# A change to a kernel

A Trainium2 kernel in raw Bass. Each change is traced through the code before it is run; then its result is given, and at the end why.

## The inputs

From the reference program:

~~~python
D_MODEL = 1024
BATCH = 1
SEQ = 512
DEPTH = 2
D_MIX = D_MODEL
D_FF = 4 * D_MODEL
NORM_EPS = 1e-5
SHORT_CONV = 4
ATT_HEAD_DIM = 64
ATT_Q_HEADS = (D_MIX // 2) // ATT_HEAD_DIM
ATT_KV_HEADS = ATT_Q_HEADS // 4
ATT_WINDOW = 128
ROPE_THETA = 500000.0
ROPE_DIM = ATT_HEAD_DIM // 4
ML_HEADS = 4
ML_V_DIM = (D_MIX // 2) // ML_HEADS
ML_QK_DIM = ML_V_DIM // 2
ML_CHUNK = 128
ML_NORM_EPS = 1e-6
SSM_HEAD_DIM = 64
SSM_HEADS = (D_MIX // 2) // SSM_HEAD_DIM
SSM_GROUPS = 2
SSM_STATE = 128
SSM_CHUNK = 128
RW_HEAD_DIM = 64
RW_HEADS = (D_MIX // 2) // RW_HEAD_DIM
RW_DECAY_LORA = 64
RW_AAA_LORA = 64
RW_GATE_LORA = 128
RW_LN_EPS = 64e-5
N_EVEN = (DEPTH + 1) // 2
N_ODD = DEPTH // 2
ATT_Q_W = ATT_Q_HEADS * ATT_HEAD_DIM
ATT_KV_W = ATT_KV_HEADS * ATT_HEAD_DIM
ML_QK_W = ML_HEADS * ML_QK_DIM
ML_V_W = ML_HEADS * ML_V_DIM
EVEN_IN = ATT_Q_W + 2 * ATT_KV_W + 2 * ML_QK_W + 2 * ML_V_W + 2 * ML_HEADS
EVEN_OUT = ATT_Q_W + ML_V_W
SSM_INNER = SSM_HEADS * SSM_HEAD_DIM
~~~

The reference program's inputs, by name, type and shape:

~~~text
x: float32 [1, 512, 1024]
mix_norm: float32 [2, 1024]
mlp_norm: float32 [2, 1024]
w_up: float32 [2, 1024, 4096]
w_down: float32 [2, 4096, 1024]
e_w_in: float32 [1, 1024, 2312]
e_w_out: float32 [1, 1024, 1024]
att_sinks: float32 [1, 8]
ml_conv_w: float32 [1, 4, 512]
ml_conv_b: float32 [1, 512]
ml_i_bias: float32 [1, 4]
ml_f_bias: float32 [1, 4]
ml_norm: float32 [1, 512]
o_w_in: float32 [1, 1024, 3336]
o_w_out: float32 [1, 1024, 1024]
ssm_conv_w: float32 [1, 4, 1024]
ssm_conv_b: float32 [1, 1024]
ssm_dt_bias: float32 [1, 8]
ssm_a_log: float32 [1, 8]
ssm_d: float32 [1, 8]
ssm_norm: float32 [1, 512]
rw_mu: float32 [1, 1792]
rw_w0: float32 [1, 512]
rw_w2: float32 [1, 64, 512]
rw_a0: float32 [1, 512]
rw_a2: float32 [1, 64, 512]
rw_g2: float32 [1, 128, 512]
rw_k_k: float32 [1, 512]
rw_k_a: float32 [1, 512]
rw_r_k: float32 [1, 8, 64]
rw_ln_w: float32 [1, 512]
rw_ln_b: float32 [1, 512]
final_norm: float32 [1024]
~~~

## The kernel

This version passes the check below. Parts that the changes do not touch are left out, as marked.

~~~python
from contextlib import ExitStack
import numpy as np
import concourse.bass as bass
from concourse import mybir
F32 = mybir.dt.float32
F32R = mybir.dt.float32r
ALU = mybir.AluOpType
ACT = mybir.ActivationFunctionType
AX = mybir.AxisListType
P = 128
T = 512
NT = T // P
D = 1024
KT = D // P
# ... lines 15 to 27 left out
def _const_columns():
# ... lines 29 to 39 left out
    dup = np.zeros((P, 2, P), np.float32)
    for g in range(2):
        for m in range(P):
            dup[64 * g + m % 64, g, m] = 1.0
    k = np.arange(2 * P)[None, :]
    band = np.where((k > _row) & (k <= _row + P), 0.0, NEG)
# ... lines 46 to 57 stand in the diff
    reset[:, ::P] = 0.0
    odd = [
        ("pairs", pairs),
        ("four", np.concatenate([_col < _row, _row < _col, _row <= _col, _row <= _col], 1)),
        ("reset", reset),
        ("heads", np.stack([_i // 64 == 0, _i // 64 == 1], 1)),
        ("to_head", np.concatenate([np.arange(8)[None, :] == 2 * f + _row // 64 for f in range(4)], 1)),
# ... lines 65 to 68 left out
    at, out = 0, {}
# ... lines 70 to 73 left out
MAIN_COLS, EVEN_COLS = _const_columns()
MAIN_AT, MAIN_W = _offsets(MAIN_COLS)
EVEN_AT, EVEN_W = _offsets(EVEN_COLS)
STACK_A = [("mix_norm", 16), ("mlp_norm", 16), ("final_norm", 8), ("ml_conv_w", 16), ("ml_conv_b", 4),
           ("ssm_conv_w", 32), ("ssm_conv_b", 8)]
STACK_B = [("rw_mu", 14), ("rw_w0", 4), ("rw_a0", 4), ("rw_k_k", 4), ("rw_k_a", 4), ("rw_r_k", 4)]
ROWS = [("att_sinks", 8), ("ml_i_bias", 4), ("ml_f_bias", 4), ("ssm_dt_bias", 8), ("ssm_a_log", 8), ("ssm_d", 8),
        ("ml_norm", 512), ("ssm_norm", 512), ("rw_ln_w", 512), ("rw_ln_b", 512)]
def _starts(spec):
    at, out = 0, {}
# ... lines 84 to 87 left out
A_AT, A_N = _starts(STACK_A)
B_AT, B_N = _starts(STACK_B)
# ... lines 90 to 96 left out
RW_ORDER = [12, 13] + list(range(4, 8)) + list(range(4)) + list(range(8, 12))
ODD_SLOTS = ([(O_DT, ("f", "dt"))] + [(O_XBC + P * j, ("xbc", j)) for j in range(8)]
             + [(O_Z + P * j, ("f", "z", j)) for j in range(4)] + [(O_RW + P * j, ("rw", j)) for j in RW_ORDER])
# ... lines 100 to 105 stand in the diff
            yield "soft", 0
        if j == 6:
            yield "cum", 0
            yield "rope", 4
# ... lines 110 to 145 left out
    after = {14: ("ssd_front", 0), 16: ("ssd_back", 0), 17: ("ssd_front", 1), 19: ("ssd_back", 1),
             20: ("ssd_front", 2), 22: ("ssd_back", 2), 23: ("ssd_front", 3), 25: ("ssd_back", 3)}
# ... lines 148 to 188 left out
STAGE_AT = 13056
ARENA = STAGE_AT + 2 * P
class Plan:
    def __init__(self):
        self.turns = [0] * NBANK
        self.at = {}
        self.next = 0
    def put(self, *key, bank=None, times=1):
        if bank is None:
            bank = self.next
            self.next = (self.next + 1) % NBANK
        assert key not in self.at, key
        self.at[key] = (bank, self.turns[bank])
        self.turns[bank] += times
def make_plan():
# ... lines 204 to 215 stand in the diff
                if kind == "slot":
# ... lines 217 to 224 stand in the diff
                elif kind == "att_turn":
                    put("turn", item[1], 0)
# ... lines 227 to 301 left out
def trunk(nc, dram, out):
    PLAN = make_plan()
    with ExitStack() as ctx:
        def sb(name, width):
            return ctx.enter_context(nc.sbuf_tensor(name, [P, width], F32))
        def sem(name):
            return ctx.enter_context(nc.semaphore(name))
        def cut(tile, at, *shape):
            n = int(np.prod(shape))
            v = tile[:, at:at + n]
            if len(shape) == 2:
                v = v.rearrange("p (a b) -> p a b", b=shape[1])
            if len(shape) == 3:
                v = v.rearrange("p (a b c) -> p a b c", b=shape[1], c=shape[2])
            return v
        ps = ctx.enter_context(nc.psum_tensor("ps", [P, NBANK, BANK], F32))
        h_t = sb("h", KT * T)
        y_t = sb("y_mix", KT * T)
# ... lines 320 to 324 left out
        main_t = sb("main", MAIN_W)
        cols_t = sb("cols", A_N + B_N)
# ... lines 327 to 329 left out
        with ExitStack() as inner:
            hn_hi = sbr(inner, "hn_hi", KT * T)[:, :].rearrange("p (k t) -> p k t", t=T)
            hn_lo = sbr(inner, "hn_lo", KT * T)[:, :].rearrange("p (k t) -> p k t", t=T)
# ... lines 333 to 337 left out
        rms_t = sb("rms", T)[:, :]
        relu_t = sb("relu", 2 * T)[:, :].rearrange("p (a t) -> p a t", a=2)
# ... lines 340 to 345 left out
        ident, ones, upper, blocks = const("ident"), const("ones"), const("upper"), const("blocks")
        eps = const("eps")
        def col_a(name, i):
            return cols_t[:, A_AT[name] + i:A_AT[name] + i + 1]
        def col_b(name, i):
            return cols_t[:, A_N + B_AT[name] + i:A_N + B_AT[name] + i + 1]
        def row(name, width):
            return rows_t[:, R_AT[name]:R_AT[name] + width]
        def over(ap, axis, n):
# ... lines 355 to 357 left out
            return v.to_broadcast(shape)
        def h8(ap):
            return ap.rearrange("p (c d) -> p c d", d=64)
        bank_full = [sem(f"bank_full{b}") for b in range(NBANK)]
        bank_free = [sem(f"bank_free{b}") for b in range(NBANK)]
# ... lines 363 to 369 stand in the diff
        stack_in = sem("stack_in")
        rows_in = sem("rows_in")
        lora_in = sem("lora_in")
        out_done = sem("out_done")
        dve_step = sem("dve_step")
        act_step = sem("act_step")
        stack_zero = sem("stack_zero")
        squared = sem("squared")
# ... lines 378 to 384 stand in the diff
            return ps[:, PLAN.at[key][0], :]
        def free(eng, *key):
            b, turn = PLAN.at[key]
            if turn:
                eng.wait_ge(bank_free[b], turn)
            return ps[:, b, :]
        def full(eng, *key):
            b, turn = PLAN.at[key]
            eng.wait_ge(bank_full[b], turn + 1)
            return ps[:, b, :]
        def drained(eng, *key):
            b, turn = PLAN.at[key]
            eng.wait_ge(bank_free[b], turn + 1)
        def full_sem(*key):
            return bank_full[PLAN.at[key][0]]
        def free_sem(*key):
            return bank_free[PLAN.at[key][0]]
        base = {}
        n_slots = 0
        for layer in range(2):
# ... lines 405 to 411 left out
        for layer in range(2):
# ... lines 413 to 425 left out
        even_t = take(EVEN_W)
        def even_const(name):
            at, w = EVEN_AT[name]
            return even_t[:, at:at + w]
        x_tok_in = rwkv_raw[:, 0:NT * D].rearrange("p (n d) -> p n d", n=NT)
# ... lines 431 to 433 left out
        f_tile = [cut(rwkv_raw, 2048, 2, T), cut(y_t, 3072, 2, T)]
        k_dup = take(2, P + T)
        v_dup = take(NT + 1, 2, P)
        conv_at = pos[0]
        conv_in = take(4, T + 3)
# ... lines 439 to 444 stand in the diff
        k_w = cut(arena, conv_at, NT, 256)
        w_ml = cut(late, 0, 4, 4, P)
        k_keep = cut(rwkv_raw, 0, 2, 512)
        dg = cut(arena, conv_at + 1024, 2, 4 * P)
        mtmp = cut(rwkv_raw, 3072, 2, 4 * P)
        qkw = cut(rwkv_raw, 2048, 2, 4 * P)
        n_sb = cut(rwkv_raw, 4096, 2, 2, 129 * 2)
# ... lines 452 to 454 left out
        def tiny(*shape):
            at = sm_at[0]
            sm_at[0] += int(np.prod(shape))
            assert sm_at[0] <= 640
            return cut(small, at, *shape)
        a_mx, a_nm, a_se, a_rs, a_es, a_l = (tiny(3, 4) for _ in range(6))
        fg, af, lf, li, gg, gmax, cmx, mx, marr, mm, dfa, dfb, wi_arg, em_arg = (tiny(NT, 4) for _ in range(14))
# ... lines 462 to 467 stand in the diff
        pos[0] = 0
        z_tok = take(NT, 512)
# ... lines 470 to 506 left out
        wa2 = lora[:, 0:512]
        g2 = lora[:, 512:1024]
# ... lines 509 to 526 left out
                 "kkraw inv_zero inv_filled omka_ready f_scaled x_out_right root_inverted sub_turned k_gained "
                 "kk_inverted tilde_kr o_gained y_ml_gated affine_made ml_normed affine_step").split()
        S = {n: sem(n) for n in names}
# ... lines 530 to 537 stand in the diff
                sp.dma_start(raw_w[:, n % RING], src).then_inc(w_full[n % RING], 16)
# ... lines 539 to 544 stand in the diff
                up = dram["w_up"][layer].rearrange("(k p) c -> p k c", p=P)
                down = dram["w_down"][layer].rearrange("(k p) c -> p k c", p=P)
                b0 = base["mlp", layer]
                with sp.Fori(0, 4) as i:
                    for s in range(16):
                        sp.wait_ge(w_cut, i * 16 + (b0 + s - RING + 1))
                        src = (up[:, :, bass.ds(i * (KT * SW) + s * SW, SW)] if s < 8 else
                               down[:, bass.ds(i * KT, KT), (s - 8) * SW:(s - 7) * SW])
                        sp.dma_start(raw_w[:, (b0 + s) % RING], src).then_inc(w_full[(b0 + s) % RING], 16)
            for t in range(NT):
                sp.wait_ge(S["x_out"], t + 1)
                sp.wait_ge(S["x_out_right"], t + 1)
                sp.dma_start(out[0, t * P:(t + 1) * P, :], arena[:, t * D:(t + 1) * D]).then_inc(out_done, 16)
            sp.wait_ge(out_done, 16 * NT)
        @block.gpsimd
        def _(pool):
# ... lines 561 to 563 left out
            for tile, spec, at in ((arena[:, STAGE_AT:STAGE_AT + P], STACK_A, A_AT),
                                   (arena[:, STAGE_AT + P:STAGE_AT + 2 * P], STACK_B, B_AT)):
                for name, n in spec:
                    a = dram[name]
                    axes = " ".join("abcd"[:len(a.shape)])
                    flat = a.rearrange(axes + " -> (" + axes + ")") if len(a.shape) > 1 else a
# ... lines 570 to 582 stand in the diff
            for layer in range(2):
                for n in range(base["in", layer], base["mlp", layer]):
                    pool.wait_ge(w_high, n + 1)
# ... lines 586 to 627 left out
        N_STACK = len(STACK_A) + len(STACK_B)
        stage_a, stage_b = arena[:, STAGE_AT:STAGE_AT + P], arena[:, STAGE_AT + P:STAGE_AT + 2 * P]
        @block.tensor
        def _(pe):
            mm = nc.tensor.matmul
            def close(ins, *key):
                ins.then_inc(full_sem(*key), 1)
            def turn(key, parts):
                o = free(pe, *key)
                for j, src in enumerate(parts):
                    ins = nc.tensor.transpose(o[:, j * P:(j + 1) * P], src, ident)
# ... lines 639 to 645 stand in the diff
                    o, (a_hi, a_lo), (b_hi, b_lo) = pairs(k)
                    mm(o, a_hi, b_hi, start=(k == 0), stop=False)
# ... lines 648 to 656 left out
            def operand_ready(phase):
                return lambda k: pe.wait_ge(normed, KT * phase + k + 1)
# ... lines 659 to 691 left out
            def even():
                dup = even_const("dup").rearrange("p (g m) -> p g m", g=2)
                turned = 0
                for item in even_front():
                    kind, u = item[0], item[1]
                    n, g = (u // 2, u % 2) if kind in ("score", "att_out") else (None, None)
                    if kind == "slot":
                        project_in(0, u)
# ... lines 700 to 705 stand in the diff
                        close(mm(free(pe, "rope", u), even_const("rot"), qk_raw[:, u, :], start=True, stop=True),
                              "rope", u)
                    elif kind == "dup":
                        pe.wait_ge(S["rope_done"], 1)
                        close(mm(free(pe, "dup", u), dup[:, u, :], k_rot, start=True, stop=True), "dup", u)
                    elif kind == "score":
                        if u == 0:
                            drained(pe, "dup", 1)
                            drained(pe, "dup", 0)
# ... lines 715 to 728 left out
                    elif kind == "att_out":
                        o = free(pe, "att", u)
                        for blk in range(2):
                            drained(pe, "turn", u, blk)
                            ins = mm(o, v_dup[:, n + blk, g, :], att_pt[:, u % 2, blk, :],
                                     start=(blk == 0), stop=(blk == 1))
# ... lines 735 to 740 stand in the diff
                        close(mm(o[:, 16:32], ones, lf_, start=True, stop=True), "cum", 0)
                    elif kind in ("g_row", "m_row"):
                        pe.wait_ge(S["g_diag" if kind == "g_row" else "m_diag"], u + 1)
                        close(mm(free(pe, kind, u), ones, dg[:, u % 2, :], start=True, stop=True), kind, u)
# ... lines 745 to 788 left out
            def odd():
# ... lines 790 to 887 left out
                for item in rwkv_chunks():
# ... lines 889 to 984 left out
                    else:
                        drained(pe, "rk_tok", n)
                        drained(pe, "rb_tok", n)
                        o = free(pe, "s_rw", n)
# ... lines 989 to 992 left out
                        close(ins, "s_rw", n)
                pe.wait_ge(S["y_rw_ready"], NT)
# ... lines 995 to 1015 stand in the diff
            close(ins, "norm", 4)
            pe.wait_ge(normed, KT * 7)
# ... lines 1018 to 1021 left out
        def _(act):
            steps = [0]
            A = nc.scalar.activation
            def link(ins):
                steps[0] += 1
                ins.then_inc(act_step, 1)
                act.wait_ge(act_step, steps[0])
            def drain(dst, *key, src=None, scale=1.0):
                o = full(act, *key)
                A(dst, o if src is None else src, ACT.Copy, scale=scale).then_inc(free_sem(*key), 1)
            next_slot = [0]
            def high_part(n):
                A(w_hi[:, n % CUT], raw_w[:, n % RING], ACT.Copy).then_inc(w_high, 1)
            def cut_next():
                n = next_slot[0]
                if n == n_slots:
                    return
                next_slot[0] += 1
                act.wait_ge(w_full[n % RING], 16 * (n // RING + 1))
                if n >= CUT:
                    b, turn = slot_use[n - CUT]
                    act.wait_ge(bank_full[b], turn + 1)
# ... lines 1044 to 1060 stand in the diff
                for f in range(4):
                    drain(y_mix[:, 4 + f, :], turned, f)
                for f in range(4):
                    drained(act, turned, f)
                    A(hid_hi[:, 4 + f, :], y_mix[:, 4 + f, :], ACT.Copy).then_inc(high, 1)
            def high_gained(gain, j):
                k = j % KT
                A(hn_hi[:, k, :], h[:, k, :], ACT.Copy, scale=col_a(gain, j)).then_inc(high, 1)
# ... lines 1069 to 1074 left out
            def mlp(layer):
                def hidden(i, j):
                    b, t0 = PLAN.at["mlp", layer, j]
                    act.wait_ge(bank_free[b], i * 2 + (t0 + 1))
                    A(relu_t[:, j % 2, :], relu_t[:, j % 2, :], ACT.Square).then_inc(hid_square, 1)
                    act.wait_ge(hid_square, i * 8 + (32 * layer + j + 1))
                    A(hid_hi[:, j, :], relu_t[:, j % 2, :], ACT.Copy).then_inc(hid_high, 1)
# ... lines 1082 to 1094 left out
                for s in range(16):
                    cut_next()
                    if s < 8:
                        hidden(3, s)
                    else:
                        b, t0 = PLAN.at["mlp", layer, s - 8]
                        act.wait_ge(bank_free[b], t0 + 8)
# ... lines 1102 to 1120 stand in the diff
            f_count = 0
            def drain_feature(layer, key, buf):
                drain(f_tile[layer][:, buf, :], *key)
            for item in even_front():
# ... lines 1125 to 1130 stand in the diff
                    elif key[0] == "qk":
                        drain(conv_in[:, key[1], 3:], *key)
                    else:
                        drain(qk_raw[:, key[1] if key[0] == "q" else 4, :], *key)
                    cut_next()
                    if u == 7:
# ... lines 1137 to 1142 stand in the diff
                        for g in range(2):
                            ins = A(v_dup[:, 1:NT + 1, g, 64 * j:64 * j + 64], o[:, :, g, :], ACT.Copy)
                    ins.then_inc(free_sem("v_att"), 1)
                elif kind == "turn" and u[0] == "v":
                    drain(v_ml[:, :, u[1], 0:P], *u, src=bank(u).rearrange("p (n d) -> p n d", n=NT))
                elif kind == "turn" and u[0] == "o":
                    drain(column_block(o_gate, u[1]), *u, src=bank(u).rearrange("p (n d) -> p n d", n=NT))
                elif kind == "dup":
                    act.wait_ge(S["halo"], 3)
                    drain(k_dup[:, u, P:], "dup", u)
                elif kind == "att_exp":
                    b = u % 3
                    act.wait_ge(S["att_max"], u + 1)
                    for j in range(4):
                        A(att_p[b][:, j, :], att_p[b][:, j, :], ACT.Exp, bias=a_nm[:, b, j:j + 1],
                          accum_out=a_rs[:, b, j:j + 1])
                    A(a_es[:, b, :], a_se[:, b, :], ACT.Exp).then_inc(S["att_exp"], 1)
                elif kind == "att_turn":
                    for blk in range(2):
                        drain(att_pt[:, u % 2, blk, :], "turn", u, blk)
                elif kind == "att_out":
# ... lines 1164 to 1169 left out
                    ins.then_inc(free_sem("att", u), 1)
                elif kind == "soft":
                    act.wait_ge(S["soft_e"], 1)
                    link(A(af, af, ACT.Exp, scale=-1.0))
                    A(af, af, ACT.Ln, bias=1.0).then_inc(S["soft_l"], 1)
# ... lines 1175 to 1184 left out
            for a in range(2):
                drain(k_keep[:, a, :], "k_tok", a)
            for j in range(4):
                drained(act, "o", j)
            A(o_gate, o_gate, ACT.Sigmoid).then_inc(S["o_sig"], 1)
            def ml_root(n):
                act.wait_ge(S["hm_done"], n + 1)
                A(mv[:, 4 * n:4 * n + 4, 1], mv[:, 4 * n:4 * n + 4, 1], ACT.Sqrt, bias=eps[:, 1:2]).then_inc(S["ln_root"], 1)
            for n in range(NT):
                for a in range(2):
                    if n >= 2:
                        act.wait_ge(S["hm_done"], n - 1)
                    drain(n_sb[:, n % 2, a, :], "num", n, a, src=bank(("num", n, a))[:, 0:258])
# ... lines 1198 to 1207 left out
            def ssm_squares(n):
                act.wait_ge(S["z_silu"], n + 1)
                for g in range(2):
                    link(A(z_tok[:, n, g * 256:(g + 1) * 256], s_y[:, n, g * 256:(g + 1) * 256], ACT.Square,
                           accum_out=gss[:, 2 * n + g:2 * n + g + 1]))
            f_count = 0
            for item in odd_front():
                kind = item[0]
                if kind == "slot":
# ... lines 1217 to 1220 left out
                    elif key[0] == "xbc":
                        drain(xbc_in[:, key[1], 3:], *key)
                    else:
                        drain(raw[:, key[1], 1:], *key)
# ... lines 1225 to 1233 left out
                elif kind == "turn" and item[1][0] == "z":
                    key = item[1]
                    o = full(act, *key).rearrange("p (n d) -> p n d", n=NT)
                    A(column_block(z_tok, key[1]), o, ACT.Silu).then_inc(free_sem(*key), 1)
                    if key[1] == 2:
                        act.wait_ge(rows_in, 16 * len(ROWS))
# ... lines 1240 to 1248 left out
                elif kind == "ssd_front":
# ... lines 1250 to 1255 left out
                    for half in range(2):
                        act.wait_ge(S["s_masked"], 2 * n + half + 1)
                        for j in range(4):
                            c = 8 * n + 4 * half + j
                            ins = A(s_w[:, half, j * P:(j + 1) * P], s_t[:, half, j * P:(j + 1) * P], ACT.Exp,
                                    bias=nacum[:, c:c + 1])
# ... lines 1262 to 1270 left out
            A(gss, gss, ACT.Sqrt, scale=1.0 / 256, bias=eps[:, 0:1]).then_inc(S["s_root"], 1)
            act.wait_ge(S["mixed"], 14)
            o = full(act, "kk_sum")
            A(rms_t[0:8, :], o[0:8, :], ACT.Sqrt).then_inc(free_sem("kk_sum"), 1)
            def ln_root(n):
                act.wait_ge(S["ln2_var"], n + 1)
                A(lnv[:, n, :], lnv[:, n, :], ACT.Sqrt, scale=1.0 / 64, bias=eps[:, 2:3]).then_inc(S["ln2_root"], 1)
            def sub_blocks(f, par):
                o = full(act, "sub", f, par).rearrange("p (n s) -> p n s", n=NT)
                for q in range(P // SUB):
                    rows = slice(q * SUB, (q + 1) * SUB)
                    ins = A(sub_tok[rows, :, 2 * f + par::8].rearrange("p s n -> p n s"), o[rows, :, rows], ACT.Copy,
                            scale=-1.0)
                ins.then_inc(free_sem("sub", f, par), 1)
            act.wait_ge(S["omka_ready"], 1)
            for f in range(4):
                o = full(act, "decay", f)
                A(decay_s[:, f, :], o, ACT.Sigmoid, bias=col_b("rw_w0", f)).then_inc(free_sem("decay", f), 1)
                o = full(act, "a", f)
                A(a_s[:, f, :], o, ACT.Sigmoid, bias=col_b("rw_a0", f)).then_inc(free_sem("a", f), 1)
# ... lines 1291 to 1293 left out
            for f in range(4):
# ... lines 1295 to 1300 left out
                A(cum_now[:, b, :], cum_now[:, b, :], ACT.Exp, scale=DECAY_K).then_inc(S["cum_exps"], 1)
                if f == 0:
                    for i in range(4):
                        drain(y_mix[:, i, :], "y_ssm", i)
                if f == 1:
                    for n in range(NT):
                        drain(g_tok[:, n, :], "g_tok", n)
                if f == 2:
                    sub_blocks(0, 0)
                    sub_blocks(0, 1)
                    for n in range(NT):
                        drain(v_tok[:, n, :], "rv_tok", n)
            A(e_s, e_a, ACT.Exp, scale=-DECAY_K).then_inc(S["scales"], 1)
# ... lines 1314 to 1317 left out
            def turned(n):
                if n >= 2:
                    full(act, "s_rw", n - 2)
                drain(k_tok[:, n % 2, :], "rk_tok", n)
                drain(bb_tok[:, n % 2, :], "rb_tok", n)
# ... lines 1323 to 1331 left out
            for n in range(NT):
                fill_inverses(n)
                for half in range(2):
                    hs = slice(4 * half, 4 * half + 4)
                    o = full(act, "pt", n, 1, half)[0:HALF, :].rearrange("p (a t) -> p a t", a=4)
                    A(inv_q[0:HALF, hs, :], o[:, :, HALF:], ACT.Copy).then_inc(free_sem("pt", n, 1, half), 1)
                for half in range(2):
                    hs = slice(4 * half, 4 * half + 4)
                    o = full(act, "dt_", n, 1, half)[0:HALF, 0:4 * HALF].rearrange("p (a t) -> p a t", a=4)
                    A(inv_t[0:HALF, hs, HALF:], o, ACT.Copy, scale=-1.0).then_inc(free_sem("dt_", n, 1, half), 1)
                drain(rhs_sb, "rhs", n)
# ... lines 1343 to 1348 left out
                drain(neg_u, "u", n, scale=-1.0)
                drain(y_rw[:, n, :], "y", n)
# ... lines 1351 to 1358 left out
            A(token_root, o[:, 0:NT], ACT.Sqrt, scale=1.0 / D, bias=eps[:, 0:1]).then_inc(free_sem("norm", 4), 1)
            act.wait_ge(S["root_inverted"], 1)
            for t in range(NT):
                o = full(act, "result", t, 0)
                A(arena[:, t * D:t * D + 512], o, ACT.Copy, scale=token_root[:, t:t + 1]).then_inc(S["x_out"], 1)
        @block.vector
        def _(dve):
            steps = [0]
            V = nc.vector
            def link(ins):
                steps[0] += 1
# ... lines 1370 to 1376 stand in the diff
                    V.tensor_tensor(rms_t, rms_t, relu_t[:, k % 2, :], ALU.add).then_inc(summed, 1)
                else:
                    V.tensor_copy(rms_t, relu_t[:, k % 2, :]).then_inc(summed, 1)
# ... lines 1380 to 1405 stand in the diff
                        full(dve, "y_rw", f)
                for k in range(KT):
                    dve.wait_ge(high, KT * (3 * layer + 1) + k + 1)
                    V.tensor_tensor(hid_lo[:, k, :], y_mix[:, k, :], hid_hi[:, k, :].bitcast(F32), ALU.subtract
                                    ).then_inc(normed, 1)
            def low_gained(phase, gain, j):
                k = j % KT
                dve.wait_ge(high, KT * phase + k + 1)
                V.scalar_tensor_tensor(out=hn_lo[:, k, :], in0=h[:, k, :], scalar=col_a(gain, j),
                                       in1=hn_hi[:, k, :].bitcast(F32), op0=ALU.mult, op1=ALU.subtract
                                       ).then_inc(normed, 1)
            def project_out(layer):
                low_mixed(layer)
                for k in range(KT):
                    o = full(dve, "out", layer, k)
                    V.tensor_tensor(h[:, k, :], h[:, k, :], o, ALU.add).then_inc(free_sem("out", layer, k), 1)
# ... lines 1422 to 1426 left out
            def mlp(layer):
                def hidden(i):
                    for j in range(8):
                        b, t0 = PLAN.at["mlp", layer, j]
                        dve.wait_ge(bank_full[b], i * 2 + (t0 + 1))
                        V.scalar_tensor_tensor(out=relu_t[:, j % 2, :], in0=ps[:, b, :], scalar=0.0, in1=rms_t,
                                               op0=ALU.max, op1=ALU.mult).then_inc(bank_free[b], 1)
                        dve.wait_ge(hid_high, i * 8 + (32 * layer + j + 1))
                        V.tensor_tensor(hid_lo[:, j, :], relu_t[:, j % 2, :], hid_hi[:, j, :].bitcast(F32), ALU.subtract
                                        ).then_inc(hid_ready, 1)
                        dve.wait_ge(hid_ready, i * 8 + (32 * layer + j + 1))
                def add(i, j):
# ... lines 1439 to 1445 stand in the diff
                        low_gained(3, "mix_norm", 8 + j)
                    else:
                        V.tensor_scalar(y_mix[:, j, :], h[:, j, :], col_a("final_norm", j), None, ALU.mult
                                        ).then_inc(normed, 1)
# ... lines 1450 to 1459 left out
            def conv(dst, src, w, b, i, tiles, signal):
                link(V.tensor_scalar(dst, src[:, 0:T], col_a(w, i), col_a(b, i), ALU.mult, ALU.add))
                for tap in range(1, 4):
                    ins = V.scalar_tensor_tensor(out=dst, in0=src[:, tap:tap + T], scalar=col_a(w, tap * tiles + i),
                                                 in1=dst, op0=ALU.mult, op1=ALU.add)
                    if tap < 3:
# ... lines 1466 to 1475 stand in the diff
            V.memset(v_ml[:, :, :, 128:129], 1.0).then_inc(S["v_ones"], 1)
            dve.wait_ge(rows_in, 16 * len(ROWS))
            g_ps = full(dve, "gates").rearrange("p (n c) -> p n c", n=NT)[:, :, P - 8:]
            link(V.tensor_tensor(li, g_ps[:, :, 0:4], over(row("ml_i_bias", 4), 1, NT), ALU.add))
            V.tensor_tensor(fg, g_ps[:, :, 4:8], over(row("ml_f_bias", 4), 1, NT), ALU.add).then_inc(free_sem("gates"), 1)
# ... lines 1481 to 1491 left out
            V.tensor_copy(cumb, o[:, 0:32].rearrange("p (a b) -> p a b", a=2)).then_inc(free_sem("cum", 0), 1)
# ... lines 1493 to 1502 left out
            def gate_maxima(n):
                o = full(dve, "g_row", n).rearrange("p (a t) -> p a t", a=4)
                link(V.tensor_reduce(gmax[:, n, :], o, AX.X, ALU.max))
                V.tensor_tensor(mtmp[:, n % 2, :].rearrange("p (a t) -> p a t", a=4), o, over(const("add_ts"), 1, 4),
                                ALU.add).then_inc(free_sem("g_row", n), 1)
# ... lines 1508 to 1527 left out
            def weight_exponents(n):
# ... lines 1529 to 1531 left out
                V.tensor_tensor(mtmp[:, n % 2, :].rearrange("p (a t) -> p a t", a=4), over(const("add_st"), 1, 4), o,
                                ALU.subtract).then_inc(free_sem("m_row", n), 1)
                drained(dve, "m_row", n)
                dve.sem_inc(S["wl_ready"], 1)
                if n + 2 < NT:
                    diag(dg[:, n % 2, :], mm_[:, n + 2, :], S["m_diag"])
            dve.wait_ge(even_in, 16)
            cos, sin = even_const("cos"), even_const("sin")
            for i in (4, 0, 1, 2, 3):
# ... lines 1541 to 1543 left out
                V.tensor_tensor(relu_t[:, i % 2, :], o, sin, ALU.mult).then_inc(free_sem("rope", i), 1)
                link(V.tensor_tensor(dst, qk_raw[:, i, :], cos, ALU.mult))
                drained(dve, "rope", i)
                V.tensor_tensor(dst, dst, relu_t[:, i % 2, :], ALU.add).then_inc(S["rope_done"], 1)
            sinks = row("att_sinks", 8)
            band, first = even_const("band"), even_const("first")
            def att_scores(u):
# ... lines 1551 to 1557 left out
                for par in range(2):
                    o = full(dve, "score", u, par).rearrange("p (a k) -> p a k", a=2)
                    V.scalar_tensor_tensor(out=att_p[b][:, 2 * par:2 * par + 2, :], in0=o, scalar=0.125,
                                           in1=over(band if n else first, 1, 2), op0=ALU.mult, op1=ALU.add
                                           ).then_inc(free_sem("score", u, par), 1)
# ... lines 1563 to 1974 left out
def kernel(**inputs):
# ... lines 1976 to 1978 left out
    arrays, dram = {}, {}
# ... lines 1980 to 1983 left out
    for name, a in data.items():
        arrays[f"in_{name}"] = a
        dram[name] = nc.dram_tensor(f"in_{name}", a.shape, mybir.dt.from_np(a.dtype), kind="ExternalInput").ap()
# ... lines 1987 to 1990 left out
~~~

## The check

Each version is built for the chip and then run in the instruction-level simulator with its race detector on. The run must end, and the outputs must be finite and agree with the reference within bounds. A version can fail by a data race, a semaphore race, a deadlock, NaN or inf, wrong values, a read of memory that it has not written, or a refusal by the build. The simulator fills memory that was never written with NaN and refuses most reads of bytes that still belong to an earlier tile. The race detector takes semaphore waits and drains, with what follows from them, as order. Queue order serves between TensorE's matmuls and transposes, except in the row-tile case below; on another engine it does not order a compute instruction's write after an earlier compute instruction's read, whatever the distance. It also counts as data races, when nothing orders them, two engines on one PSUM bank and 32-partition quadrant, reads included; two matmuls from different row tiles of one tiling mode into one bank and quadrant; and two Pool instructions in which different Q7 cores both read or both write the same 16 partitions, the cores being counted from each operand's start partition. A wait on an engine's compute instruction covers its earlier compute instructions. Most reads of SBUF or PSUM bytes last written under another tensor's name are refused, padding included.

## Change 1, to the kernel above

~~~diff
--- before.py
+++ after.py
@@ -46,12 +46,13 @@
     first = np.where((k > _row) & (k <= _row + P) & (k >= P), 0.0, NEG)
     even = [("cos", cos), ("sin", sin), ("rot", rot), ("dup", dup.reshape(P, -1)), ("band", band), ("first", first)]
     common = [
-        ("ident", np.eye(P)), ("ones", np.ones((P, P))),
+        ("ident", np.eye(P)),
+        ("eps", np.repeat(np.array([[1e-5, 1e-6, 64e-5, 0.0]]), P, 0)),
+        ("ones", np.ones((P, P))),
         ("upper", _row <= _col),
         ("blocks", (_row // 64) == (_col // 64)),
         ("add_st", np.where(_row <= _col, 0.0, NEG)),
         ("add_ts", np.where(_col <= _row, 0.0, NEG)),
-        ("eps", np.repeat(np.array([[1e-5, 1e-6, 64e-5, 0.0]]), P, 0)),
     ]
     pairs = (((_col // SUB) % 2 == 1) & ((_row // SUB) == (_col // SUB) - 1))[:, (_i // SUB) % 2 == 1]
     reset = np.ones((P, T))
@@ -100,6 +101,10 @@
 def even_front():
     for j in range(11):
         yield "slot", j
+        if j == 0:
+            for k in range(KT):
+                yield "x", k
+            yield "stacks", 0
         if j == 1:
             yield "turn", ("gates",)
         if j == 4:
@@ -204,12 +209,10 @@
     plan = Plan()
     put = plan.put
     for k in range(KT):
-        put("x", k)
+        put("hn", k)
     for layer in range(2):
-        put("norm", 2 * layer)
-        if layer == 0:
-            put("stack_a")
-            put("stack_b")
+        if layer:
+            put("norm", 2 * layer)
         if layer == 0:
             for item in even_front():
                 kind = item[0]
@@ -217,8 +220,13 @@
                     put(*EVEN_SLOTS[item[1]][1])
                 elif kind == "turn":
                     put(*item[1])
-                elif kind in ("rope", "dup"):
+                elif kind == "x" and item[1] == KT - 1:
+                    put(*item, bank=plan.at["x", 0][0])
+                elif kind in ("rope", "dup", "x"):
                     put(*item)
+                elif kind == "stacks":
+                    put("stack_a")
+                    put("stack_b")
                 elif kind == "score":
                     put("score", item[1], 0)
                     put("score", item[1], 1)
@@ -363,7 +371,10 @@
         w_full = [sem(f"w_full{r}") for r in range(RING)]
         w_high = sem("w_high")
         w_cut = sem("w_cut")
-        x_in = sem("x_in")
+        x_in = [sem(f"x_in{n}") for n in range(NT)]
+        gain_in = sem("gain_in")
+        x_root = sem("x_root")
+        x_normed = sem("x_normed")
         ident_in = sem("ident_in")
         main_in = sem("main_in")
         even_in = sem("even_in")
@@ -378,7 +389,6 @@
         rms_root = sem("rms_root")
         normed = sem("normed")
         summed = sem("summed")
-        scaled = sem("scaled")
         high = sem("high")
         hid_square, hid_high, hid_ready = sem("hid_square"), sem("hid_high"), sem("hid_ready")
         def bank(key):
@@ -439,6 +449,8 @@
         conv_out = take(4, T)
         v_ml = take(NT, 4, 129)
         o_gate = take(NT, 512)
+        gain_row = o_gate.rearrange("p n d -> p (n d)")[:, 0:D]
+        hn_tok = cut(y_t, 0, NT, D)
         att_p = [cut(rwkv_raw, 0, 4, 256), cut(rwkv_raw, 1024, 4, 256),
                  relu_t.rearrange("p a t -> p (a t)").rearrange("p (j k) -> p j k", k=256)]
         att_pt = y_mix[:, 4:, :].rearrange("p (a b) t -> p a b t", a=2)
@@ -462,6 +474,7 @@
         cumb = tiny(2, 16)
         wgt_arg = tiny(NT, 4)
         dn = tiny(2, 4)
+        x_rms = tiny(NT)
         st6 = tiny(4, 6)
         mv = tiny(16, 2)
         raw = cut(rwkv_raw, 0, 14, T + 1)
@@ -530,8 +543,21 @@
         block = ctx.enter_context(nc.Block())
         @block.sync
         def _(sp):
-            sp.dma_start(x_tok_in, dram["x"][0].rearrange("(n p) d -> p n d", p=P)).then_inc(x_in, 16)
-            sp.dma_start(main_t[:, 0:2 * P], dram["main_const"][:, 0:2 * P]).then_inc(ident_in, 16)
+            first = MAIN_AT["ones"][0]
+            sp.dma_start(main_t[:, 0:first], dram["main_const"][:, 0:first]).then_inc(ident_in, 16)
+            sp.dma_start(gain_row, dram["mix_norm"][0:1, :].to_broadcast([P, D])).then_inc(gain_in, 16)
+            def load_x(n):
+                sp.dma_start(x_tok_in[:, n, :], dram["x"][0, n * P:(n + 1) * P, :]).then_inc(x_in[n], 16)
+            def load_constants():
+                sp.dma_start(main_t[:, first:], dram["main_const"][:, first:]).then_inc(main_in, 16)
+                sp.dma_start(even_t, dram["even_const"]).then_inc(even_in, 16)
+                for name, n in ROWS:
+                    sp.dma_start(row(name, n), dram[name][0:1, :].to_broadcast([P, n])).then_inc(rows_in, 16)
+                sp.dma_start(wa2[0:64, :], dram["rw_w2"][0]).then_inc(lora_in, 16)
+                sp.dma_start(wa2[64:128, :], dram["rw_a2"][0]).then_inc(lora_in, 16)
+                sp.dma_start(g2, dram["rw_g2"][0]).then_inc(lora_in, 16)
+            load_x(0)
+            load_x(1)
             def load(n, src):
                 if n >= RING:
                     sp.wait_ge(w_cut, n - RING + 1)
@@ -539,6 +565,11 @@
             for layer in range(2):
                 for j, (c0, _) in enumerate(EVEN_SLOTS if layer == 0 else ODD_SLOTS):
                     load(base["in", layer] + j, w_in[layer][:, c0:c0 + SW].rearrange("(k p) c -> p k c", p=P))
+                    if layer == 0 and j == 0:
+                        load_x(2)
+                        load_x(3)
+                    if layer == 0 and j == 1:
+                        load_constants()
                 for j in range(KT):
                     load(base["out", layer] + j,
                          w_out[layer][:, j * SW:(j + 1) * SW].rearrange("(k p) c -> p k c", p=P))
@@ -570,13 +601,6 @@
                     pool.dma_start(tile[at[name]:at[name] + n, :], flat.rearrange("(n p) -> n p", p=P)
                                    ).then_inc(stack_in, 16)
                     n_stack += 1
-            pool.dma_start(main_t[:, 2 * P:], dram["main_const"][:, 2 * P:]).then_inc(main_in, 16)
-            pool.dma_start(even_t, dram["even_const"]).then_inc(even_in, 16)
-            for name, n in ROWS:
-                pool.dma_start(row(name, n), dram[name][0:1, :].to_broadcast([P, n])).then_inc(rows_in, 16)
-            pool.dma_start(wa2[0:64, :], dram["rw_w2"][0]).then_inc(lora_in, 16)
-            pool.dma_start(wa2[64:128, :], dram["rw_a2"][0]).then_inc(lora_in, 16)
-            pool.dma_start(g2, dram["rw_g2"][0]).then_inc(lora_in, 16)
             def low_part(n):
                 nc.gpsimd.tensor_tensor(w_lo[:, n % CUT], raw_w[:, n % RING], w_hi[:, n % CUT].bitcast(F32), ALU.subtract
                                         ).then_inc(w_cut, 1)
@@ -639,7 +663,7 @@
                 close(ins, *key)
             def norm(i):
                 o = free(pe, "norm", i)
-                pe.wait_ge(summed, KT * (i + 1))
+                pe.wait_ge(summed, KT * i)
                 close(mm(o, ones, rms_t, start=True, stop=True), "norm", i)
             def products(pairs):
                 for k in range(KT):
@@ -700,6 +724,12 @@
                     elif kind == "turn":
                         turn_projected(0, u, turned % 2)
                         turned += 1
+                    elif kind == "x":
+                        turn(("x", u), [x_tok_in[:, t, u * P:(u + 1) * P] for t in range(NT)])
+                    elif kind == "stacks":
+                        pe.wait_ge(stack_in, 16 * N_STACK)
+                        for key, tile in (("stack_a", stage_a), ("stack_b", stage_b)):
+                            close(nc.tensor.transpose(free(pe, key)[:, 0:P], tile, ident), key)
                     elif kind == "rope":
                         drained(pe, *(("q", u) if u < 4 else ("k",)))
                         pe.wait_ge(even_in, 16)
@@ -735,6 +765,7 @@
                         close(ins, "att", u)
                     elif kind == "cum":
                         pe.wait_ge(S["lf_ready"], 1)
+                        pe.wait_ge(main_in, 16)
                         o = free(pe, "cum", 0)
                         lf_ = lf.rearrange("p a b -> p (a b)")
                         mm(o[:, 0:16], upper, lf_, start=True, stop=True)
@@ -995,21 +1026,21 @@
                 for f in range(4):
                     turn(("y_rw", f), [y_rw[:, n, f * P:(f + 1) * P] for n in range(NT)])
             pe.wait_ge(ident_in, 16)
-            pe.wait_ge(x_in, 16)
-            for k in range(KT):
-                turn(("x", k), [x_tok_in[:, n, k * P:(k + 1) * P] for n in range(NT)])
+            for n in range(NT):
+                pe.wait_ge(x_normed, n + 1)
+                for k in range(KT):
+                    ins = nc.tensor.transpose(bank(("hn", k))[:, n * P:(n + 1) * P], hn_tok[:, n, k * P:(k + 1) * P],
+                                              ident)
+                    if n == NT - 1:
+                        close(ins, "hn", k)
             for layer in range(2):
-                norm(2 * layer)
-                if layer == 0:
-                    pe.wait_ge(stack_in, 16 * N_STACK)
-                    for key, tile in (("stack_a", stage_a), ("stack_b", stage_b)):
-                        close(nc.tensor.transpose(free(pe, key)[:, 0:P], tile, ident), key)
-                    pe.wait_ge(main_in, 16)
+                if layer:
+                    norm(2 * layer)
                 (even if layer == 0 else odd)()
                 project_out(layer)
                 norm(2 * layer + 1)
                 mlp(layer)
-            pe.wait_ge(summed, KT * 5)
+            pe.wait_ge(summed, KT * 4)
             o = free(pe, "norm", 4)
             for t in range(NT):
                 ins = mm(o[:, t:t + 1], rms_t[:, t * P:(t + 1) * P], ones[:, 0:1], start=True, stop=True)
@@ -1044,17 +1075,17 @@
                     act.wait_ge(w_cut, n - CUT + 1)
                 high_part(n)
             def square(i, k):
-                n = KT * i + k
+                n = KT * (i - 1) + k
                 if k >= 2:
                     act.wait_ge(summed, n - 1)
                 A(relu_t[:, k % 2, :], h[:, k, :], ACT.Square).then_inc(squared, 1)
             def norm(i):
                 o = full(act, "norm", i)
                 A(rms_t, o, ACT.Sqrt, scale=1.0 / D, bias=eps[:, 0:1]).then_inc(free_sem("norm", i), 1)
-            def cut_normed():
-                for k in range(KT):
-                    act.wait_ge(scaled, k + 1)
-                    A(hn_hi[:, k, :], relu_t[:, k % 2, :], ACT.Copy).then_inc(high, 1)
+            def token_root_mean(n):
+                act.wait_ge(x_in[n], 16)
+                link(A(h_t[:, n * D:(n + 1) * D], x_tok_in[:, n, :], ACT.Square, accum_out=x_rms[:, n:n + 1]))
+                A(x_rms[:, n:n + 1], x_rms[:, n:n + 1], ACT.Sqrt, scale=1.0 / D, bias=eps[:, 0:1]).then_inc(x_root, 1)
             def cut_mixed(turned):
                 for k in range(4):
                     A(hid_hi[:, k, :], y_mix[:, k, :], ACT.Copy).then_inc(high, 1)
@@ -1102,19 +1133,17 @@
                         square(2 * layer + 2, s - 8)
                         if layer == 0:
                             high_gained("mix_norm", 8 + s - 8)
+            act.wait_ge(ident_in, 16)
+            token_root_mean(0)
+            token_root_mean(1)
+            cut_next()
+            token_root_mean(2)
+            token_root_mean(3)
             for k in range(KT):
-                drain(h[:, k, :], "x", k)
-            cut_next()
-            cut_next()
-            for k in range(KT):
-                drained(act, "x", k)
-                square(0, k)
-            act.wait_ge(main_in, 16)
-            norm(0)
-            for key, at, n in (("stack_a", 0, A_N), ("stack_b", A_N, B_N)):
-                o = full(act, key)
-                A(cols_t[:, at:at + n], o[:, 0:n], ACT.Copy).then_inc(free_sem(key), 1)
-            cut_normed()
+                o = full(act, "hn", k)
+                A(hn_hi[:, k, :], o, ACT.Copy).then_inc(high, 1)
+                if k == 3:
+                    cut_next()
             def column_block(tile, j):
                 return tile[:, :, j * P:(j + 1) * P]
             turned = 0
@@ -1125,6 +1154,11 @@
                 kind, u = item
                 if kind == "slot":
                     key = EVEN_SLOTS[u][1]
+                    if u == 0:
+                        for k in range(KT):
+                            if k % 2 == 0:
+                                drain(h[:, k, :], "x", k)
+                        full(act, "x", KT - 1)
                     if key[0] == "f":
                         drain_feature(0, key, f_count % 2)
                         f_count += 1
@@ -1137,6 +1171,10 @@
                         for i in range(4):
                             act.wait_ge(S["conv_ready"], i + 1)
                             A(conv_out[:, i, :], conv_out[:, i, :], ACT.Silu).then_inc(S["silu_done"], 1)
+                elif kind == "stacks":
+                    for key, at, n in (("stack_a", 0, A_N), ("stack_b", A_N, B_N)):
+                        o = full(act, key)
+                        A(cols_t[:, at:at + n], o[:, 0:n], ACT.Copy).then_inc(free_sem(key), 1)
                 elif kind == "turn" and u[0] == "v_att":
                     o = full(act, "v_att").rearrange("p (n g d) -> p n g d", n=NT, g=2)
                     for j in range(2):
@@ -1370,7 +1408,7 @@
                 ins.then_inc(dve_step, 1)
                 dve.wait_ge(dve_step, steps[0])
             def sum_squares(i, k):
-                n = KT * i + k
+                n = KT * (i - 1) + k
                 dve.wait_ge(squared, n + 1)
                 if k:
                     dve.wait_ge(summed, n)
@@ -1380,26 +1418,6 @@
             def norm(i):
                 drained(dve, "norm", i)
                 link(V.reciprocal(rms_t, rms_t))
-                if i == 0:
-                    drained(dve, "stack_a")
-                    drained(dve, "stack_b")
-                    dve.wait_ge(main_in, 16)
-                if i:
-                    return
-                for k in range(KT):
-                    if k >= 2:
-                        low(i, k - 2)
-                    V.scalar_tensor_tensor(out=relu_t[:, k % 2, :], in0=h[:, k, :], scalar=col_a("mix_norm", k),
-                                           in1=rms_t, op0=ALU.mult, op1=ALU.mult
-                                           ).then_inc(scaled, 1)
-                low(i, KT - 2)
-                low(i, KT - 1)
-            def low(i, k):
-                phase = [0, 2, 3, 5][i]
-                dve.wait_ge(high, KT * phase + k + 1)
-                V.tensor_tensor(hn_lo[:, k, :], relu_t[:, k % 2, :], hn_hi[:, k, :].bitcast(F32), ALU.subtract
-                                ).then_inc(normed, 1)
-                dve.wait_ge(normed, KT * phase + k + 1)
             def low_mixed(layer):
                 if layer == 1:
                     for f in range(4):
@@ -1439,7 +1457,7 @@
                     b, t0 = PLAN.at["mlp", layer, j]
                     dve.wait_ge(bank_full[b], i * 2 + (t0 + 2))
                     V.tensor_tensor(h[:, j, :], h[:, j, :], ps[:, b, :], ALU.add).then_inc(bank_free[b], 1)
-                dve.wait_ge(summed, KT * (2 * layer + 2))
+                dve.wait_ge(summed, KT * (2 * layer + 1))
                 def final(j):
                     sum_squares(2 * layer + 2, j)
                     if layer == 0:
@@ -1466,10 +1484,24 @@
                         link(ins)
                     else:
                         ins.then_inc(signal, 1)
-            drained(dve, "x", KT - 1)
+            dve.wait_ge(gain_in, 16)
+            for n in range(NT):
+                dve.wait_ge(x_root, n + 1)
+                link(V.reciprocal(x_rms[:, n:n + 1], x_rms[:, n:n + 1]))
+                V.scalar_tensor_tensor(out=hn_tok[:, n, :], in0=x_tok_in[:, n, :], scalar=x_rms[:, n:n + 1], in1=gain_row,
+                                       op0=ALU.mult, op1=ALU.mult).then_inc(x_normed, 1)
             for k in range(KT):
-                sum_squares(0, k)
-            norm(0)
+                o = full(dve, "hn", k)
+                dve.wait_ge(high, k + 1)
+                V.tensor_tensor(hn_lo[:, k, :], o, hn_hi[:, k, :].bitcast(F32), ALU.subtract).then_inc(normed, 1)
+                dve.wait_ge(normed, k + 1)
+                dve.sem_inc(free_sem("hn", k), 1)
+            for k in range(1, KT, 2):
+                o = full(dve, "x", k)
+                V.tensor_copy(h[:, k, :], o).then_inc(free_sem("x", k), 1)
+            drained(dve, "stack_a")
+            drained(dve, "stack_b")
+            dve.wait_ge(main_in, 16)
             V.memset(k_dup[:, :, 0:P], 0.0).then_inc(S["halo"], 1)
             V.memset(v_dup[:, 0, :, :], 0.0).then_inc(S["halo"], 1)
             V.memset(conv_in[:, :, 0:3], 0.0).then_inc(S["halo"], 1)
~~~

### Trace

1. The hunks in order.
 - Constants: `eps` moves behind `ident`; `ones` now starts at column 132.
 - `even_front`: after slot 0 come `x` 0..7 and `stacks`.
 - `make_plan`: eight `hn` entries first, no `norm` 0, `x` 7 forced onto the bank of `x` 0, the stacks after it.
 - Semaphores: `x_in[4]`, `gain_in`, `x_root`, `x_normed`; `scaled` removed.
 - Buffers: `gain_row` in `o_gate`, `hn_tok` over `y_t`, `x_rms` in `small`.
 - SP: the x load is split in four, a gain load is added, and the constant loads move here; Pool loses the constants.
 - PE: `summed` thresholds, `x` and `stacks` items, a `main_in` wait at `cum`, a new `hn` prologue.
 - ACT: `token_root_mean`, the `hn_hi` copies, even `h` drains, the stacks item.
 - DVE: `sum_squares` renumbered, `low` removed, a new prologue.

2. Constants. `first = MAIN_AT["ones"][0]` is 128 + 4 = 132, so `ident_in` covers `ident` and `eps`. ACT waits `ident_in` before its first bias from `eps`, and only `eps` is visible as a constant on ACT, so its lost `main_in` wait is covered. On PE, norm 0 is gone. The items before `cum` (slot, turn, x, stacks) use no constant but `ident`, and `cum` waits `main_in` before `upper` and `ones`. Every later `ones` use follows in queue order. DVE waits `main_in` before the memsets. The old 2*P split held ident and ones, which shows that the common list comes first. Closed.

3. Bank numbers, with eight banks: `hn` k is bank k, turn 0. Slot 0 is bank 0 turn 1. `x` 0..6 are banks 1..7 turn 1. `x` 7 is bank 1 turn 2, and `next` stays 0. `stack_a` is bank 0 turn 2, `stack_b` bank 1 turn 3, slot 1 bank 2 turn 2. PE issues in that same order: `hn`, slot 0, x, stacks, slot 1. Each turn has one close and one free.

4. Can this cycle? ACT at slot 0 drains x 0, 2, 4, 6 and then does `full(act, "x", KT - 1)` before it drains bank 0. PE for x 7 needs `bank_free[1]` >= 2, which is hn 1 by DVE plus x 0 by ACT, both earlier. An x 7 in bank 0 would have waited for the slot 0 drain; the forced bank avoids that. `stack_a` needs `bank_free[0]` >= 2 (hn 0, slot 0), which ACT gives next. `stack_b` needs `bank_free[1]` >= 3, x 7 by DVE, whose queue after the `hn` loop is only x 1, 3, 5, 7. DVE then waits for the stacks, which ACT copies after slot 0 and one `cut_next`. Slot 1 needs x 1 freed by DVE. No cycle.

5. The `cut_next` at k == 3 could block if CUT were 1, because it would wait for slot 0, which needs all `high` values. The earlier order also made two cuts before any `hn_hi`, so with CUT 1 it could not have run. CUT is at least 2, and the first two cuts wait only for `w_full`. SP issues loads 0 and 1 with x 2, 3 between and nothing that waits on compute. The constants follow load 1. Closed.

6. First-trip ordering. SP writes x row n with `x_in[n]`. ACT waits for it, squares into `h_t[:, n*D:(n+1)*D]` with the sum in `x_rms`, links, then takes Sqrt and increments `x_root`. The link orders the read of the sum. DVE waits `x_root` n+1, links its reciprocal, and uses it as the scalar, which matters because the Trainium skill's Vector engine page says the pipeline drain does not make a same-engine read after write safe. `gain_in` is waited first. Both tensor inputs are SBUF from partition 0. `x_normed` then releases PE. n = 3 is the same with count 4. The gain is row 0 of `mix_norm`, D wide, layer 0's gain.

7. Does `gain_row` collide? If the takes begin at 0: 1920 (even) + 1280 + 1280 + 2060 + 2048 + 2064 = 10652, and `o_gate` ends at 12700, below STAGE_AT 13056. The start position and lines 431 to 433 are not printed, but `take` gives disjoint pieces. `conv_in`, `v_dup`, `k_dup` and `v_ml` are separate, so the DVE memsets do not touch it. ACT writes `o_gate` after PE results that follow `x_normed`. Closed.

8. `hn` banks. PE fills bank k by four transposes over n; each overwrites its own 128 columns. The Trainium skill's PSUM page says clearing the written bits leaves data intact, so the earlier columns survive. Only n = 3 closes. ACT reads bank k and increments `high`; DVE waits `full` and then `high` k+1 before reading, so the two reads of one bank never overlap. `dve.wait_ge(normed, k + 1)` precedes `dve.sem_inc(free_sem("hn", k), 1)`, so the sequencer's increment follows both reads' completion. `high` and `normed` end at 8 as the later phases expect.

9. Are x and `hn_tok` overwritten too early? `f_tile[0]` is rwkv_raw 2048..3071, inside x row 2. ACT waits for x 7 full before draining slot 0, so all PE reads of `x_tok_in` and `hn_tok` are done. DVE's reads are behind `x_normed`, and ACT's own squares are linked. Conv and q/k drains come later still. Closed by that `full`.

10. `h`. ACT's scratch squares over all of `h_t` are linked before `x_root`. DVE writes the odd k after `x_root` 4, ACT the even k after its own links. DVE's later read of its odd tiles is covered by `drained(dve, "stack_b")`, bank 1 at 4, which is downstream of x 7. ACT's even drains precede its stack copies, so the same wait covers them. Closed.

11. `summed`. i = 1 gives n = k, so sums reach 8, and PE norm(1) waits 8. i = 2: 16; i = 3: 24; i = 4: 32, against the final `KT * 4`. In `mlp`, DVE waits 8*(2*layer+1), 8 or 24, the totals before i = 2 and i = 4. ACT's square waits n - 1: at i = 1, k = 2 that is 1; at i = 4, k = 7 (n = 31) it is 30. Consistent. `relu_t` and `rms_t` have no reader of the removed phase among the printed lines.

12. `cols_t`. ACT copies the stacks, and DVE waits for both frees before any `col_a`. PE waits `stack_in` at 16*N_STACK before the transposes; Pool's zeroing and stack DMAs remain. The moved `rows_in` and `lora_in` loads keep counts and full-total waits, and their destinations are first written here. `even_in` still has its waits in `rope` and on DVE.

13. Space and counts. `x_rms` adds 4 columns under `assert sm_at[0] <= 640`. The printed pieces come to 72 + 224 + 32 + 16 + 8 + 4 + 24 + 32 = 412; further tiny pieces are left out. Semaphores rise by 3 + 3 - 1 = 5; the full list is left out. Neither can be settled further. The ACT dispatch takes `kind, u = item`, and both new items have two fields.

14. Weighing. No printed line yields a race, a cycle or a wrong count. The riskiest new access is the slot 0 drain into `f_tile[0]`, over x row 2 that PE is transposing; `full(act, "x", KT - 1)` closes it, and the shared bank of x 0 and x 7 keeps it from deadlocking. Residual doubt lies in left-out users of the small tile, the semaphores and `y_t`. The forecast is that it passes.

Verdict before the run: it passes the check (chance of passing: 84 in 100).

### Result

The version passed the check. It also gave the right result on a Trainium2 chip.

## Why change 1 passed

A near version deadlocked:

~~~text
DeadlockException: Deadlock detected!
simulate(): machine quiescent with 26 timeline(s) still parked — deadlock:
  core 0 I-510: parked on SemWait { wait: SyncWait { sync_type: semaphore, id: 120, ant_name: Some("w_high"), wait_mode: sem_ge_imm, wait_value: Some(3), wait_reg: None }, receive_overhead_ns: 35 }
  core 0 I-5166: parked on SemWait { wait: SyncWait { sync_type: semaphore, id: 100, ant_name: Some("bank_full0"), wait_mode: sem_ge_imm, wait_value: Some(3), wait_reg: None }, receive_overhead_ns: 4 }
[cut]
~~~

From that version to this one:

~~~diff
--- before.py
+++ after.py
@@ -221,4 +221,6 @@
                 elif kind == "turn":
                     put(*item[1])
+                elif kind == "x" and item[1] == KT - 1:
+                    put(*item, bank=plan.at["x", 0][0])
                 elif kind in ("rope", "dup", "x"):
                     put(*item)
~~~

The riskiest place is the bank of `x` 7. On ACT, item `slot` 0 runs `full(act, "x", KT - 1)` before it drains slot 0, so that the drain cannot overwrite token rows which PE still transposes. PE must therefore finish `x` 7 while slot 0 still holds bank 0.

The `hn` entries take turn 0 of banks 0 to 7, slot 0 takes bank 0 turn 1, and `x` 0 to 6 take banks 1 to 7 turn 1. Plain round robin gives `x` 7 bank 0, turn 2. PE then needs `bank_free[0]` at 2, the slot 0 drain, while ACT waits for `x` 7 first. The near version's message shows this: a wait on `bank_full0` for 3 is turn 2 plus 1, which is the wait for `x` 7. ACT's `full` makes it, and so does DVE's `full(dve, "x", k)` at k = 7; the printed line does not name the engine. The wait on `w_high` for 3 is likely downstream, since ACT makes its third cut only after draining slot 0.

`put(*item, bank=plan.at["x", 0][0])` puts `x` 7 in bank 1, turn 2. PE then needs `bank_free[1]` at 2: `hn` 1 freed by DVE and `x` 0 drained by ACT ahead of its `full`. The rule comes from the code: a bank's next turn may not depend on a drain that itself waits for that turn.

The trace in hindsight. The forecast was right. Step 4 decided it: it says "An x 7 in bank 0 would have waited for the slot 0 drain", and the near run confirms it with `bank_full0` parked at 3. Step 9 takes slot 0 to be drained into `f_tile[0]`, but the slot's key is left out; step 7 assumes a start position of 0; step 13 left the small tile and the semaphore total open. The pass settles the build limits and shows no race at those places in the simulator. The chip result was right as well.

To carry over. When a change makes an engine wait for a later PSUM result before it drains an earlier one, work out both bank turns and check that the later result does not need the bank that the earlier one still holds.
